# A change to a kernel

A Trainium2 kernel in raw Bass. Each change is traced through the code before it is run; then its result is given, and at the end why.

## The inputs

From the reference program:

~~~python
D_MODEL = 2048
BATCH = 1
SEQ = 256
DEPTH = 2
N_A_LAYERS = DEPTH // 2
N_B_LAYERS = DEPTH - N_A_LAYERS
MEM_LEN = 256
MEM_HEADS = 4
MEM_HEAD_DIM = 128
MEM_WIDTH = MEM_HEADS * MEM_HEAD_DIM
MIX_WIDTH = D_MODEL
POOL_WIDTH = MIX_WIDTH - MEM_WIDTH
POOL_WINDOWS = (2, 4, 8, 16)
N_POOL_GROUPS = len(POOL_WINDOWS)
POOL_GROUP = POOL_WIDTH // N_POOL_GROUPS
DIFF_HEAD_DIM = 64
DIFF_V_DIM = 2 * DIFF_HEAD_DIM
DIFF_HEADS = POOL_WIDTH // DIFF_V_DIM
DIFF_QK_WIDTH = DIFF_HEADS * DIFF_HEAD_DIM
DIFF_V_WIDTH = DIFF_HEADS * DIFF_V_DIM
KV_WIDTH = 2 * DIFF_QK_WIDTH + DIFF_V_WIDTH
ROPE_THETA = 500000.0
ROPE_DIM = DIFF_HEAD_DIM // 4
D_FF = 4 * D_MODEL
Q_BLOCK = 128
EPS = 1e-6
NEG_INF = -1e30
DEPTH_2 = 1
LRU_WIDTH = D_MODEL
LRU_BLOCKS = 16
LRU_BLOCK_DIM = LRU_WIDTH // LRU_BLOCKS
LRU_C = 8.0
CONV_WIDTH = 4
CONV_LEFT = 2
N_HEADS = 16
N_KV_HEADS = 4
HEAD_DIM = 128
GROUP = N_HEADS // N_KV_HEADS
ATTN_WIDTH = N_HEADS * HEAD_DIM
KV_WIDTH_2 = N_KV_HEADS * HEAD_DIM
def setup_inputs(seed=0):
    out = dict(first_inputs(seed))
    for name, value in second_inputs(seed + 1).items():
        if name != "x":
            out[name + "_2"] = value
    return out
def setup_inputs(seed=0):
    import zlib
    import numpy as np
    out = dict(_drawn_inputs(seed))
    spreads = {}
    factors = {'mix_norm': 5.922,
     'mem_norm': 8.0,
     'mem_q_norm': 8.0,
     'mem_k_norm': 8.0,
     'ffn_norm': 3.266,
     'kv_norm': 6.663,
     'k_norm': 8.0,
     'q_norm': 8.0,
     'subln_norm': 63.282,
     'norm_pre_w_2': 10.231,
     'conv_b_2': 16.898,
     'lru_b_r_2': 64.0,
     'lru_b_i_2': 64.0,
     'attn_sink_2': 200.0,
     'norm_post_w_2': 106.059}
    for name, (base, spread) in spreads.items():
        noise = np.random.default_rng([zlib.crc32(name.encode()), seed]).standard_normal(out[name].shape)
        drawn = base * np.exp(spread * noise) if base else spread * noise
        out[name] = __import__('jax').numpy.asarray(drawn.astype(out[name].dtype))
    for name, factor in factors.items():
        out[name] = (out[name] * factor).astype(out[name].dtype)
    return out
~~~

## The kernel

This version passes the check below. Parts that the changes do not touch are left out, as marked.

~~~python
import itertools
import math
from contextlib import ExitStack
import numpy as np
import concourse.bass as bass
from concourse import mybir
P = 128
TOK = 256
TB = TOK // P
D = 2048
NK = D // P
GW = 512
SLAB_K = 2
NSLAB = NK // SLAB_K
SLAB = SLAB_K * GW
RAW = 4
# ... lines 17 to 25 left out
QKW = DH * DK
# ... lines 27 to 38 left out
                  ("mem1", NK), ("pre", NK), ("mq0", 1), ("mq1", 1), ("mk0", 1), ("mk1", 1), ("subln", 1),
                  ("pscale", POOLW // P), ("convw", 4 * LB), ("convb", LB), ("br", 2 * LB), ("bi", 2 * LB),
                  ("lam", 2 * LB)):
    PCOL[_name] = _at
    _at += _n
# ... lines 44 to 49 stand in the diff
NCON = CR2 + 2 * TB * ROPE2
class N:
    def __init__(self, base, coef=0, reg=None):
        self.base, self.coef, self.reg = base, coef, reg
    def __mul__(self, k):
# ... lines 55 to 64 left out
def at(n):
    v = n.v if isinstance(n, N) else n
    assert not isinstance(v, int) or v > 0
    return v
class Group:
    def __init__(self, w, row, col, src, order=None, pieces=None, fold=None):
        self.w, self.row, self.col, self.src, self.fold = w, row, col, src, fold
# ... lines 72 to 74 left out
class Schedule:
# ... lines 76 to 85 left out
        self.info = {}
# ... lines 87 to 91 left out
    def at(self, eng, slab, name, *args):
        self.steps[eng].setdefault(slab, []).append((name, args))
    def weave(self, a, b, first):
        order = [(a, k) for k in first[0]] + [(b, k) for k in first[0]]
        for part in first[1:]:
            order += [(a, k) for k in part] + [(b, k) for k in part]
        assert len(order) == 2 * NSLAB
        for i, (g, k) in enumerate(order):
# ... lines 100 to 108 left out
    def epilogue(self, g, kind, *args, late=False):
        s = self.end(g)
        self.at("act", s + (2 if late else 1), "epi_" + kind, g, *args)
        self.at("dve", s + (3 if late else 1), "epi_" + kind, g, *args)
    def tail(self, slab_pe, slab_split, source, dst, kt, gain=None, lent=None):
# ... lines 114 to 121 left out
    def turned(self, slab_turn, slab_split, source, dst, kt, gain=None, room="u0"):
# ... lines 123 to 130 left out
    def attention(self, j, p):
        for name, off in (("in", 0), ("score", 1), ("pt", 5), ("pv", 6), ("ot", 7)):
            self.at("pe", p + off, "att_" + name, j)
        for name, off in (("qk", 3), ("exp", 4), ("pt", 8), ("hi", 10)):
# ... lines 135 to 137 left out
    def roomy(self, j, p):
        for name, off in (("in", 0), ("score", 1), ("pt", 5), ("pv", 7), ("ot", 9)):
            self.at("pe", p + off, "att_" + name, j)
        for name, off in (("qk", 3), ("exp", 5), ("pt", 8), ("hi", 11)):
# ... lines 142 to 144 left out
    def pair(self, i, p, score, pt):
        for name, at in (("in", p), ("score", score), ("pt", pt)):
            self.at("pe", at, "dif_" + name, i)
        for name, at, *a in (("qk", p + 3), ("exp", score + 4, 0), ("exp", score + 5, 1), ("pt", pt + 3)):
            self.at("act", at, "dif_" + name, i, *a)
        for name, at, a in (("smx", score + 3, 0), ("smx", score + 4, 1), ("prob", score + 5, 0),
                            ("prob", score + 6, 1)):
# ... lines 152 to 169 left out
def plan():
    sc = Schedule()
    S = NSLAB
# ... lines 173 to 188 left out
    sc.groups[q].need[0] = [("tail_lo", sc.tails - 1)]
# ... lines 190 to 215 left out
    def project_out(layer, src, dst, rst_ffn, first_order=None, need=(), woven=None):
# ... lines 217 to 231 left out
    def ffn(layer, rst, a, z, next_rst, next_gain):
        first = sc.group(f"w_ff1{layer}", 0, 0, a)
        sc.fed_late(first)
        sc.loops[first + 1] = dict(layer=layer, tail0=sc.tails, staged0=sc.staged, turn0=sc.turns, rst=rst, a=a, z=z)
        for _ in range(8 * (NCHUNK - 1)):
# ... lines 237 to 268 left out
        return sc.group(w, 0, col, 0, pieces=pieces, fold=fold)
# ... lines 270 to 282 left out
    sc.info.update(mem=(g0, m0), v=(v0, v1, v2), pv=(None, v1, None))
# ... lines 284 to 295 left out
    sc.epilogue(m1, "memv")
# ... lines 297 to 333 left out
    for i, g in enumerate(qs):
        sc.epilogue(g, "store", "u", 5, GW * i, late=True)
# ... lines 336 to 338 left out
    sc.epilogue(k, "store", "k2", 5, 0, late=True)
    sc.epilogue(v, "store", "v2", 5, 0, late=True)
# ... lines 341 to 343 left out
    for i, g in enumerate(ga):
        sc.epilogue(g, "silu", sc.halves, sc.tails, i, 0, late=True)
# ... lines 346 to 349 left out
    for i, g in enumerate(ul):
        sc.epilogue(g, "stage", sc.tails, late=True)
        sc.turned(S * (g + 1) + 4, S * (g + 1) + 12, ("out", g), "ut", 4 * i, room="x")
    gl = [sc.group("w_in_2", 0, D + GW * i, 0) for i in range(4)]
    for i, g in enumerate(gl):
        sc.epilogue(g, "silu", sc.halves, sc.tails, 4, 0, late=True)
# ... lines 356 to 364 left out
    for i, g in enumerate(ml):
        sc.epilogue(g, "sigm", sc.halves, sc.tails, 4, i, late=True)
# ... lines 367 to 380 left out
    for i in range(4):
# ... lines 382 to 388 left out
        sc.epilogue(a, "proj_a", i)
        sc.epilogue(b, "proj_b", sc.tails)
        if i < 3:
            sc.turned(S * (b + 1) + 1, S * (b + 2) + 1, ("out", b), 0, 4 * i, room="kv")
        else:
            sc.tail(S * (b + 1) + 3, S * (b + 1) + 5, ("out", b), 0, 4 * i)
    sc.at("pool", S * (b + 1) + 1, "x_back", a)
    for i in range(4):
        g = sc.group("w_out_2", 0, GW * i, 0)
# ... lines 398 to 404 stand in the diff
    ALU, ACT, AX = mybir.AluOpType, mybir.ActivationFunctionType, mybir.AxisListType
    sc = plan()
    S = NSLAB
    GALL = len(sc.groups)
    ctx = ExitStack()
    with ctx:
        place = {}
        def sb(name, cols, dt=f32):
            at = nc.sbuf_base
            place[name] = (at, at + 4 * cols)
            return ctx.enter_context(nc.sbuf_tensor(name, [P, cols], dt))
        def sem(name):
            return ctx.enter_context(nc.semaphore(name))
        raw = sb("raw", RAW * SLAB)
        whi, wlo = sb("whi", RAW * SLAB, f32r), sb("wlo", RAW * SLAB, f32r)
        sets = [(sb("set0_hi", NK * TOK, f32r), sb("set0_lo", NK * TOK, f32r)),
# ... lines 421 to 426 left out
        qk = sb("qk", 4 * TOK)
# ... lines 428 to 438 left out
        sets.append(tuple(nc.alloc_sbuf_tensor_at(n, [P, NK * TOK], f32r, offset=at[0])
# ... lines 440 to 453 left out
        gpost = u[:, 0:D]
# ... lines 455 to 465 left out
        fin_ss, fin_rs = small[:, 120:128], small[:, 128:130]
        lruc = sb("lruc", 4 * 2 * LB)
        xhs = ob
        acc = [ctx.enter_context(nc.psum_tensor(f"acc{i}", [P, TB * GW], f32)) for i in range(2)]
# ... lines 470 to 476 left out
        def pair_t(i):
            if i in (0, 2, 4):
                return two(stage_b, 2 * TOK)
            return two(qk, 2 * TOK) if i == 1 else tokens(u, POOLW, GW, D)
        def quad_bank(i):
            lent = sc.info["pv"][i]
            return tp if lent is None else acc[lent % 2]
        pair_score, pair_prob = (tp, sd), (prob, prob_b)
        def tail_bank(lent):
# ... lines 486 to 489 left out
            return tp if lent is None else acc[lent % 2]
# ... lines 491 to 501 left out
        ld = [sem(f"slab_loaded{i}") for i in range(RAW)]
        w_hi, w_lo, mm = sem("w_hi"), sem("w_lo"), sem("slab_multiplied")
        out_of = [sem("group_out0"), sem("group_out1")]
        names = ("tail_tp", "tail_hi", "tail_lo", "shuffled", "staged", "x_stat", "rstd_ok", "stage_th",
                 "att_in", "att_qk", "att_score", "att_smx", "att_exp", "att_prob", "att_pt", "att_ptc",
                 "att_pv", "att_o", "att_ot", "att_hi", "att_lo", "dif_in", "dif_qk", "dif_score",
                 "dif_smx", "dif_exp", "dif_prob", "dif_pt", "dif_ptc", "dif_pv", "dif_o",
                 "norm_square", "norm_sum", "rope_gain", "hgain_in",
                 "mk_norm", "mk_tp", "mk_t", "mq_norm", "q_norm", "k_norm", "rope",
# ... lines 511 to 517 stand in the diff
                 "x_out", "x_again", "ga_out", "ga_in", "mg_out", "mg_in", "lw0_in", "lw1_in", "post_in",
                 "out_done")
        sm = {n: sem(n) for n in names}
        block = ctx.enter_context(nc.Block())
        W = {}
        for i in range(2):
            for n in ("w_in", "w_out", "w_mem_kv", "w_ff1", "w_ff2"):
                W[f"{n}{i}"] = A[n][i]
# ... lines 526 to 531 stand in the diff
            return t[:, 0:TB * width].rearrange("p (b n) -> p b n", b=TB)[:, :, lo:lo + n]
        def two(t, n=GW):
            return t[:, 0:TB * n].rearrange("p (b n) -> p b n", b=TB)
        def gout(g):
            g = g if isinstance(g, N) else N(g)
            return out_of[g.base % 2], at(g.half() + 1)
        def headwise(kind, i):
# ... lines 539 to 551 left out
            return [kv[:, 2 * POOLW * b + 2 * QKW + GW * i:2 * POOLW * b + 2 * QKW + GW * (i + 1)]
                    .rearrange("p (h d) -> p h d", d=DV) for b in range(TB)], DV, None, sm["sub_ok"]
# ... lines 554 to 561 left out
        def loads(g, s):
            per = S // RAW
            pieces = [i for i, info in enumerate(sc.groups) if info.pieces]
            more = per * len([i for i in pieces if i < g.base])
            if g.base in pieces:
                more += s // RAW + 1
            return g * per + (s // RAW + 1 + more * (SLAB_K - 1))
        def segments():
            g = 0
            while g < GALL:
# ... lines 572 to 585 left out
        def source_ready(eng, src):
            kind = src[0]
            if kind == "mem":
                eng.wait_ge(sm[f"mem{src[1]}_in"], 16)
            elif kind == "mem1":
                eng.wait_ge(sm["mem2b_in" if src[1] % 2 else "mem2a_in"], at(16 * (src[1] // 2 + 1)))
            elif kind == "sub":
                eng.wait_ge(sm["sub_ok"], at(src[1] + 1))
            elif kind == "x0":
                eng.wait_ge(sm["x_in"], 16)
            elif kind == "x":
                s, n = gout(src[2])
                eng.wait_ge(s, n)
            elif kind == "out":
                s, n = gout(src[1])
                eng.wait_ge(s, n)
            elif kind == "staged":
                eng.wait_ge(sm["staged"], at(src[1] + 1))
        def source_rows(src, b):
            kind = src[0]
            if kind == "mem1":
                return mkv[:, TB * GW * (src[1] % 2) + GW * b:][:, 0:GW]
            if kind == "sub":
                return kv[:, 2 * POOLW * b + 2 * QKW + GW * src[1]:][:, 0:GW]
            if kind == "mem":
                return mem[:, D * b + GW * src[1]:][:, 0:GW]
            if kind in ("x", "x0", "x1"):
                return x[:, D * b + GW * src[1]:][:, 0:GW]
            return stage_b[:, GW * b:GW * (b + 1)]
        def source_tile(src, j, b):
            return source_rows(src, b)[:, P * j:P * (j + 1)]
        @block.sync
        def _(sp):
            def slab(g, s, w, row, col, k, pieces=None):
                n = g * S + s
                if n.base >= RAW:
                    sp.wait_ge(w_lo, at(n + (1 - RAW)))
                k = k * SLAB_K * P
                rows = (row + k).v
                dst = raw[:, (s % RAW) * SLAB:(s % RAW + 1) * SLAB]
                if isinstance(rows, int):
                    src = w[rows:rows + SLAB_K * P, :]
                else:
                    src = w[bass.ds(rows, SLAB_K * P), :]
                if pieces:
                    src = src[:, 0:2 * QKW].rearrange("(t p) (m c) -> p t m c", p=P, m=2)
                    dst = dst.rearrange("p (t m c) -> p t m c", t=SLAB_K, m=2)
                    for k in range(SLAB_K):
                        sp.dma_start(dst[:, k], src[:, k, :, col.base:col.base + GW // 2])\
                            .then_inc(ld[s % RAW], 16)
                else:
                    c = col.v
                    src = src[:, c:c + GW] if isinstance(c, int) else src[:, bass.ds(c, GW)]
                    sp.dma_start(dst.rearrange("p (t n) -> p t n", t=SLAB_K),
                                 src.rearrange("(t p) n -> p t n", p=P)).then_inc(ld[s % RAW], 16)
            def memory(i):
                sp.dma_start(tokens(mem, GW * i, GW, D),
                             A["mem"][0].rearrange("(b p) n -> p b n", p=P)[:, :, GW * i:GW * (i + 1)])\
                    .then_inc(sm[f"mem{i}_in"], 16)
            for kind, g, info in segments():
                if kind == "group":
                    for s in range(S):
                        if g == 0 and s < D // GW:
                            memory(s)
                        of, k, _, _ = sc.slab_of(g, s)
                        of = sc.groups[of]
                        slab(N(g), s, W[of.w], N(of.row), N(of.col), k, of.pieces)
                else:
                    with sp.Fori(0, NCHUNK - 1) as c:
                        cc = N(0, 1, c)
                        for k, (w, r, col, _) in enumerate(loop_groups(info, cc)):
# ... lines 657 to 667 stand in the diff
            pool.wait_ge(sm["mem3_in"], 16)
            dma(x[:].rearrange("p (b n) -> p b n", b=TB),
                A["x"][0].rearrange("(b p) n -> p b n", p=P)).then_inc(sm["x_in"], 16)
            for w, at_ in enumerate((RQN, RKN)):
                for half in range(2):
# ... lines 673 to 696 left out
            def gate_store(i, g):
                pool.wait_ge(*gout(g))
# ... lines 699 to 705 left out
            def merge_store(i, g):
                pool.wait_ge(*gout(g))
                dma(mg_dram[:, 2 * GW * i:2 * GW * (i + 1)], stage_b[:]).then_inc(sm["mg_out"], 16)
            def merge_load(i, a):
# ... lines 710 to 712 left out
                else:
                    s, n = gout(a - 1)
# ... lines 715 to 718 left out
            def lru_w(n):
# ... lines 720 to 722 left out
                for k, w in enumerate(("lru_w_r_2", "lru_w_i_2")):
                    dma(dst[:, :, k, :], A[w][0, :, n].rearrange("d i j -> i d j"))\
                        .then_inc(sm[f"lw{n % 2}_in"], 16)
            def x_back(a):
                pool.wait_ge(mm, at(S * (a + 1)))
                pool.wait_ge(sm["x_out"], 16)
                dma(x[:], x_dram).then_inc(sm["x_again"], 16)
                dma(gpost, A["post"]).then_inc(sm["post_in"], 16)
# ... lines 731 to 743 left out
            for g, info in list(sc.loops.items()) + [(GALL + 1, None)]:
# ... lines 745 to 751 left out
        def _(act):
            A_ = nc.scalar.activation
            chain = [0]
            def link(ins):
                chain[0] += 1
                ins.then_inc(sm["act_step"], 1)
                act.wait_ge(sm["act_step"], chain[0])
            def hi(g, s, fold=None):
                n = g * S + s
                act.wait_ge(ld[s % RAW], at(loads(g, s) * 16))
                if n.base >= RAW:
                    act.wait_ge(mm, at(n + (1 - RAW)))
                c = slice((s % RAW) * SLAB, (s % RAW + 1) * SLAB)
                if fold is None:
                    A_(whi[:, c], raw[:, c], ACT.Copy).then_inc(w_hi, 1)
                    return
                for t, c in rows_of(s):
                    ins = A_(whi[:, c], raw[:, c], ACT.Copy, scale=gain_of(fold, SLAB_K * s + t))
                ins.then_inc(w_hi, 1)
            def acc_of(g):
                g = g if isinstance(g, N) else N(g)
                act.wait_ge(mm, at(sc.end(g.base) if g.reg is None else g * S + S))
# ... lines 774 to 815 left out
            def epi_tanh(g, n, tails, stored, merged):
                act.wait_ge(sm["rstd_ok"], 6)
                act.wait_ge(*gout(g - 1))
                a, _ = acc_of(g)
# ... lines 820 to 823 left out
            def epi_last(g, i):
                a, _ = acc_of(g)
                for b in range(TB):
                    ins = A_(qk[:, GW * b:GW * (b + 1)], a[:, GW * b:GW * (b + 1)], ACT.Square,
                             accum_out=fin_ss[:, 4 * b + i:4 * b + i + 1])
                ins.then_inc(sm["ysq_ok"], 1)
# ... lines 830 to 844 left out
            def norm_square(kind, i, g, n):
                if g is None:
                    act.wait_ge(sm["dif_o"], i + 1)
                else:
                    act.wait_ge(*gout(g))
                if n:
                    act.wait_ge(sm["norm_sum"], n)
                views, d, _, _ = headwise(kind, i)
# ... lines 853 to 903 left out
            def att_exp(j):
                act.wait_ge(sm["att_smx"], at(j + 1))
                _, nmx, den, _ = stats[0]
                if j < B2J:
                    for r in range(4):
                        ins = A_(prob[:, TOK * r:TOK * (r + 1)], sd[:, TOK * r:TOK * (r + 1)], ACT.Exp,
                                 bias=nmx[:, r:r + 1], scale=query_scales(j)[:, r // 2, r % 2:r % 2 + 1],
                                 accum_out=den[:, r:r + 1])
# ... lines 912 to 918 left out
            def att_pt(j):
                act.wait_ge(sm["att_pt"], at(j + 1))
                A_(qk[:], sd[:], ACT.Copy).then_inc(sm["att_ptc"], 1)
            def dif_qk(i):
# ... lines 923 to 925 left out
                for m in range(2):
                    c = slice(2 * TOK * m, 2 * TOK * (m + 1))
                    ins = A_(qk[:, c], sd[:, c], ACT.Copy, scale=hgain[:, m:m + 1])
                ins.then_inc(sm["dif_qk"], 1)
            def dif_exp(i, hh):
                act.wait_ge(sm["dif_smx"], 2 * i + hh + 1)
                _, nmx, den, _ = stats[hh]
                for r in range(4):
                    pr = causal(pair_prob[hh], r)
                    ins = A_(pr, pr, ACT.Exp, bias=nmx[:, r:r + 1], scale=pair_scales(i, hh)[:, r // 2, r % 2:r % 2 + 1],
                             accum_out=den[:, r:r + 1])
                ins.then_inc(sm["dif_exp"], 1)
            def dif_pt(i):
                act.wait_ge(sm["dif_pt"], i + 1)
                A_(pair_t(i)[:, :, 0:3 * P], two(tp, 2 * TOK)[:, :, 0:3 * P], ACT.Copy).then_inc(sm["dif_ptc"], 1)
            def dif_out(i):
                act.wait_ge(sm["dif_pv"], i + 1)
                o = tokens(kv, 2 * QKW + GW * i, GW, 2 * POOLW)
                A_(o.rearrange("p b (h d) -> p h b d", d=DV),
# ... lines 945 to 947 left out
            def att_hi(j):
                act.wait_ge(sm["att_ot"], at(j + 1))
                kt = att_dst(j)
                A_(sets[1][0][:, TOK * kt:TOK * (kt + 2)], sd[:, 0:2 * TOK], ACT.Copy).then_inc(sm["att_hi"], 1)
            def pool_mid(i):
                act.wait_ge(sm["pool_mix"], at(i + 1))
                A_(qk[:, 0:PGT * TOK], sd[:, 0:PGT * TOK], ACT.Copy).then_inc(sm["pool_mid"], 1)
            def pool_hi(i):
                act.wait_ge(sm["pool_mm"], at(i + 1))
                for t in range(PGT):
                    kt = PGT * i + t
                    c = PCOL["pscale"] + kt
                    ins = A_(sets[1][0][:, TOK * kt:TOK * (kt + 1)], sd[:, TOK * t:TOK * (t + 1)], ACT.Copy,
                             scale=par[:, c:c + 1])
                ins.then_inc(sm["pool_hi"], 1)
            def gates(n):
# ... lines 964 to 967 left out
                for d in range(2):
                    for k in range(2):
                        c = (2 + k) * 2 * LB + LB * d + n
                        o = (2 * k + d) * TOK
                        ins = A_(prob[:, o:o + TOK], sd[:, (2 * d + k) * TOK:(2 * d + k + 1) * TOK],
                                 ACT.Tanh, bias=lruc[:, c:c + 1], scale=0.5)
                link(ins)
                for d in range(2):
                    th = prob[:, d * TOK:(d + 1) * TOK]
                    c, m = LB * d + n, 2 * LB + LB * d + n
                    A_(qk[:, d * TOK:(d + 1) * TOK], th, ACT.Exp,
                       bias=lruc[:, m:m + 1], scale=lruc[:, m:m + 1])
                    ins = A_(qk[:, (2 + d) * TOK:(3 + d) * TOK], th, ACT.Tanh,
                             bias=lruc[:, c:c + 1], scale=lruc[:, c:c + 1])
                ins.then_inc(sm["gates_ok"], 1)
            def root(n):
                act.wait_ge(sm["lru_sq"], n + 1)
                A_(addend, addend, ACT.Sqrt, scale=0.25).then_inc(sm["lru_root"], 1)
            def lru_hi(n):
                act.wait_ge(sm["lru_ok"], at(n + 1))
                A_(sets[2][0][:, TOK * n:TOK * (n + 1)], scan[:, 0:TOK], ACT.Copy).then_inc(sm["lru_hi"], 1)
            def lambda_exps():
                act.wait_ge(sm["lamx_ok"], 1)
                A_(lamv[:, 2:4], lamv[:, 0:2], ACT.Exp).then_inc(sm["lame_ok"], 1)
                A_(lruc[:, 6 * LB:8 * LB], lruc[:, 0:2 * LB], ACT.Exp, scale=-1.0).then_inc(sm["lexp_ok"], 1)
# ... lines 993 to 1010 left out
            for kind, g, info in segments():
# ... lines 1012 to 1015 left out
                else:
                    with act.Fori(0, NCHUNK - 1) as c:
                        cc = N(0, 1, c)
                        for k in range(8):
                            for s in range(S):
# ... lines 1021 to 1023 left out
                                if s == 1 and 1 <= k < 4:
                                    n = cc * 3 + (info["turn0"] + k - 1)
                                    tail(cc * 4 + (info["tail0"] + k - 1), info["z"], 4 * (k - 1), None, ("turned", n, "u0"))
                                if s == 1 and k < 4:
                                    epi_relu2(cc * 8 + (g + k - 1), info["rst"], q, t)
# ... lines 1029 to 1034 stand in the diff
            chain = [0]
            def link(ins):
                chain[0] += 1
                ins.then_inc(sm["dve_step"], 1)
                dve.wait_ge(sm["dve_step"], chain[0])
            def lo(g, s, fold=None):
                dve.wait_ge(w_hi, at(g * S + (s + 1)))
                if fold is not None:
                    for t, c in rows_of(s):
                        ins = V.scalar_tensor_tensor(out=wlo[:, c], in0=raw[:, c], scalar=gain_of(fold, SLAB_K * s + t),
                                                     in1=whi[:, c].bitcast(f32), op0=ALU.mult, op1=ALU.subtract)
                    ins.then_inc(w_lo, 1)
                    return
                c = slice((s % RAW) * SLAB, (s % RAW + 1) * SLAB)
                V.tensor_tensor(wlo[:, c], raw[:, c], whi[:, c].bitcast(f32), ALU.subtract).then_inc(w_lo, 1)
            def acc_of(g):
                g = g if isinstance(g, N) else N(g)
                dve.wait_ge(mm, at(sc.end(g.base) if g.reg is None else g * S + S))
                return acc[g.base % 2], out_of[g.base % 2]
            def rms(dst, ssq, n, count):
                v, h = small[:, 130:130 + count], small[:, 146:146 + count]
                i32 = mybir.dt.int32
                link(V.tensor_scalar(v, ssq, 1.0 / n, EPS, ALU.mult, ALU.add))
                link(V.tensor_scalar(h.bitcast(i32), v.bitcast(i32), 1, None, ALU.logical_shift_right))
                link(V.tensor_scalar(dst.bitcast(i32), h.bitcast(i32), -1.0, float(0x5F3759DF), ALU.mult,
                                     ALU.add))
                for k in range(3):
                    link(V.tensor_tensor(h, dst, v, ALU.mult))
                    link(V.scalar_tensor_tensor(out=h, in0=h, scalar=-0.5, in1=dst, op0=ALU.mult, op1=ALU.mult))
                    ins = V.scalar_tensor_tensor(out=dst, in0=h, scalar=1.5, in1=dst, op0=ALU.add, op1=ALU.mult)
                    if k < 2:
                        link(ins)
                return ins
            def epi_add(g, col):
                a, done = acc_of(g)
                xs = tokens(x, col, GW, D)
                V.tensor_tensor(xs, two(a), xs, ALU.add).then_inc(done, 1)
            def epi_relu2(g, k, q, tails):
                dve.wait_ge(*gout(g))
# ... lines 1074 to 1081 left out
            def epi_silu(g, n, tails, stored, merged):
# ... lines 1083 to 1085 left out
                link(V.tensor_scalar(stage_a[:], stage_a[:], 1.0, None, ALU.add))
                for b in range(TB):
                    c = slice(GW * b, GW * (b + 1))
# ... lines 1089 to 1091 left out
            def epi_sigm(g, n, tails, stored, merged):
                dve.wait_ge(sm["stage_th"], at(n + 1))
                stage_b_free(tails, stored, merged)
                V.tensor_scalar(stage_b[:], stage_a[:], 0.5, 0.5, ALU.mult, ALU.add).then_inc(out_of[g % 2], 1)
# ... lines 1096 to 1099 left out
            def epi_proj_b(g, tails):
# ... lines 1101 to 1103 left out
                V.tensor_tensor(stage_b[:], stage_b[:], stage_a[:], ALU.add).then_inc(done, 1)
            def x_rstd(k):
                dve.wait_ge(sm["x_stat"], at(4 * (k + 1)))
                link(V.tensor_reduce(rstd[k], sumsq[k].rearrange("p (b n) -> p b n", b=TB), AX.X, ALU.add))
                if k == 5:
                    link(rms(rstd[k], rstd[k], D, TB))
                    V.tensor_scalar(half_rstd, rstd[k], 0.5, None, ALU.mult).then_inc(sm["rstd_ok"], 1)
                else:
                    rms(rstd[k], rstd[k], D, TB).then_inc(sm["rstd_ok"], 1)
            def tail(t, dst, kt, gain, lent=None):
# ... lines 1114 to 1134 left out
                h, l = sets[dst]
# ... lines 1136 to 1165 left out
            def norm_sum(kind, i, g, n):
                _, d, _, _ = headwise(kind, i)
# ... lines 1168 to 1171 left out
            def norm_root(kind, i, g, n):
                _, d, _, told = headwise(kind, i)
# ... lines 1174 to 1190 left out
            def norm_rope(kind, i, g, n):
                views, _, table, told = headwise(kind, i)
# ... lines 1193 to 1225 left out
            def rope2(where, i, g):
                dve.wait_ge(*gout(g))
# ... lines 1228 to 1234 left out
            def att_smx(j):
# ... lines 1236 to 1238 left out
                mx, nmx, _, _ = stats[0]
# ... lines 1240 to 1262 left out
            def att_prob(j):
                dve.wait_ge(sm["att_exp"], at(j + 1))
                _, _, den, rden = stats[0]
# ... lines 1266 to 1268 left out
            def dif_smx(i, hh):
# ... lines 1270 to 1274 left out
                mx, nmx, _, _ = stats[hh]
# ... lines 1276 to 1287 left out
            def dif_prob(i, hh):
                dve.wait_ge(sm["dif_exp"], 2 * i + hh + 1)
                _, _, den, rden = stats[hh]
# ... lines 1291 to 1336 left out
            def lru_const():
                pad = ut.rearrange("p (n t) -> p n t", t=UTW)
                V.memset(pad[:, :, 0:2], 0.0)
                V.memset(pad[:, :, UTW - 1:UTW], 0.0).then_inc(sm["ut_pad"], 1)
            def conv(n):
                dve.wait_ge(sm["tail_hi"], at(sc.info["ut"] + n // 4 + 1))
                dve.wait_ge(sm["tail_lo"], sc.info["ut"] + n // 4 + 1)
                dve.wait_ge(sm["ut_pad"], 1)
# ... lines 1345 to 1382 left out
            def lru_lo(n):
                dve.wait_ge(sm["lru_hi"], at(n + 1))
                h, l = sets[2]
                c = slice(TOK * n, TOK * (n + 1))
                V.tensor_tensor(l[:, c], scan[:, 0:TOK], h[:, c].bitcast(f32), ALU.subtract)\
                    .then_inc(sm["lru_lo"], 1)
            def lambda_sums():
# ... lines 1390 to 1397 left out
                V.tensor_reduce(lamv[:, 0:2], ob[:, 0:2 * DK].rearrange("p (n d) -> p n d", d=DK), AX.X, ALU.add)
# ... lines 1399 to 1403 left out
                V.tensor_tensor(lruc[:, 0:w], lruc[:, 0:w], lam, ALU.max).then_inc(sm["lamx_ok"], 1)
            def lambda_done():
                dve.wait_ge(sm["lame_ok"], 1)
                link(V.tensor_tensor(lamv[:, 2:3], lamv[:, 3:4], lamv[:, 2:3], ALU.subtract))
                link(V.tensor_scalar(lamv[:, 2:3], lamv[:, 2:3], -LAM_INIT, None, ALU.add))
            def softplus(part):
# ... lines 1410 to 1412 left out
                if part == 0:
                    dve.wait_ge(sm["lexp_ok"], 1)
                    link(V.tensor_scalar(s, e, 2.0, None, ALU.add))
# ... lines 1416 to 1418 left out
                    link(V.tensor_scalar(pl, s2, 1.0 / 19, 1.0 / 17, ALU.mult, ALU.add))
                for k in ((15, 13, 11, 9), (7, 5, 3, 1))[part]:
                    link(V.tensor_tensor(pl, pl, s2, ALU.mult))
                    link(V.tensor_scalar(pl, pl, 1.0 / k, None, ALU.add))
# ... lines 1423 to 1426 left out
                link(V.scalar_tensor_tensor(out=pl, in0=pl, scalar=2.0, in1=s, op0=ALU.mult, op1=ALU.add))
# ... lines 1428 to 1433 left out
            def epi_last(g, i):
                if i == 0:
                    dve.wait_ge(sm["post_in"], 16)
                dve.wait_ge(sm["ysq_ok"], i + 1)
                a, done = acc_of(g)
                for b in range(TB):
                    ins = V.tensor_tensor(y[:, D * b + GW * i:D * b + GW * (i + 1)], a[:, GW * b:GW * (b + 1)],
                                          gpost[:, GW * i:GW * (i + 1)], ALU.mult)
# ... lines 1442 to 1458 left out
            for kind, g, info in segments():
# ... lines 1460 to 1463 left out
                else:
                    with dve.Fori(0, NCHUNK - 1) as c:
                        cc = N(0, 1, c)
                        for k in range(8):
                            for s in range(S):
# ... lines 1469 to 1477 left out
                                if s == 5 and k == 3:
                                    tail(t, info["z"], 4 * k, None)
                                if s == 1 and k >= 4:
                                    a, done = acc_of(cc * 8 + (g + k - 1))
# ... lines 1482 to 1498 stand in the diff
                if begins:
                    if of.base >= 2:
                        pe.wait_ge(out_of[of.base % 2], at(of.half()))
                    if of.reg is None and of.base in sc.lent:
                        pe.wait_ge(sm["tail_lo"], sc.lent[of.base])
                h, l = sets[src]
                for t in range(SLAB_K):
                    kt = k * SLAB_K + t
                    c = slice((s % RAW) * SLAB + GW * t, (s % RAW) * SLAB + GW * (t + 1))
                    for b in range(TB):
                        tok = slice(TOK * kt + P * b, TOK * kt + P * (b + 1))
                        first, last = begins and t == 0, ends and t == SLAB_K - 1
                        o = a[:, GW * b:GW * (b + 1)]
                        T.matmul(o, h[:, tok], whi[:, c], start=first, stop=False)
                        T.matmul(o, h[:, tok], wlo[:, c], start=False, stop=False)
                        ins = T.matmul(o, l[:, tok], whi[:, c], start=False, stop=last)
                ins.then_inc(mm, 1)
            def tail(t, src, lent=None):
                t = t if isinstance(t, N) else N(t)
                tp = tail_bank(lent)
                source_ready(pe, src)
                if lent == "sd":
                    pe.wait_ge(sm["dif_smx"], 2 * NPAIR)
                elif lent is not None:
                    pe.wait_ge(*gout(lent))
                if at_least_one(t):
                    pe.wait_ge(sm["tail_lo"], at(t))
                for j in range(4):
                    for b in range(TB):
                        o = TOK * j + P * b
                        ins = T.transpose(tp[:, o:o + P], source_tile(src, j, b), ident)
                ins.then_inc(sm["tail_tp"], 1)
            def mk_tp(l):
# ... lines 1532 to 1534 left out
                for h in range(MH):
                    for b in range(TB):
                        o = TOK * h + P * b
                        ins = T.transpose(sd[:, o:o + P], mkv[:, GW * b + MD * h:][:, 0:MD], ident)
                ins.then_inc(sm["mk_tp"], 1)
            def att_in(j):
                if j:
                    pe.wait_ge(sm["att_lo"], at(j))
                if j < B2J:
# ... lines 1544 to 1546 left out
                    for h in range(2):
                        for b in range(TB):
                            c = D * b + POOLW + MD * (2 * (j % 2) + h)
                            ins = T.transpose(sd[:, (2 * h + b) * P:(2 * h + b + 1) * P], u[:, c:c + MD], ident)
                else:
                    i = j - B2J
                    pe.wait_ge(sm["rope"], 5)
                    for h in range(2):
                        for b in range(TB):
                            c = D * b + HD2 * (2 * i + h)
                            T.transpose(sd[:, (2 * h + b) * P:(2 * h + b + 1) * P], u[:, c:c + HD2], ident)
                    for b in range(TB):
                        c = GW * b + HD2 * (i // 2)
                        ins = T.transpose(sd[:, (4 + b) * P:(5 + b) * P], mkv[:, c:c + HD2], ident)
                ins.then_inc(sm["att_in"], 1)
            def att_score(j):
                pe.wait_ge(sm["att_qk"], at(j + 1))
                for r in range(4):
# ... lines 1565 to 1567 left out
                    else:
                        k = qk[:, 4 * P:6 * P]
                    ins = T.matmul(sd[:, TOK * r:TOK * (r + 1)], qk[:, P * r:P * (r + 1)], k, start=True, stop=True)
                ins.then_inc(sm["att_score"], 1)
            def att_pt(j):
                pe.wait_ge(sm["att_prob"], at(j + 1))
                for o in range(8):
                    ins = T.transpose(sd[:, P * o:P * (o + 1)], prob[:, P * o:P * (o + 1)], ident)
                ins.then_inc(sm["att_pt"], 1)
            def att_pv(j):
                pe.wait_ge(sm["att_ptc"], at(j + 1))
                pe.wait_ge(*gout((sc.info["mem"][j // (MH // 2)] if j < B2J else sc.info["k2"]) + 1))
                for r in range(4):
                    for k in range(2):
# ... lines 1582 to 1585 left out
                        ins = T.matmul(sd[:, P * r:P * (r + 1)], qk[:, (2 * r + k) * P:(2 * r + k + 1) * P],
                                       mkv[:, c:c + P], start=k == 0, stop=k == 1)
                ins.then_inc(sm["att_pv"], 1)
            def dif_in(i):
# ... lines 1590 to 1596 left out
                for m in range(2):
                    for b in range(TB):
# ... lines 1599 to 1601 left out
                        T.transpose(sd[:, o:o + P], u[:, cq:cq + P], ident)
                        ins = T.transpose(sd[:, 4 * P + o:5 * P + o], kv[:, ck:ck + P], ident)
                ins.then_inc(sm["dif_in"], 1)
            def dif_score(i):
# ... lines 1606 to 1612 left out
                for r in range(4):
                    kc = 4 * P + 2 * P * (r // 2)
                    for hh in range(2):
                        of = slice(DK * hh, DK * (hh + 1))
                        ins = T.matmul(causal(pair_score[hh], r), qk[of, P * r:P * (r + 1)],
                                       qk[of, kc:kc + P * (r % 2 + 1)], start=True, stop=True)
                ins.then_inc(sm["dif_score"], 1)
            def dif_pt(i):
                pe.wait_ge(sm["dif_prob"], 2 * i + 2)
                for hh in range(2):
                    for o in range(3):
                        c = 2 * TOK * hh + P * o
                        ins = T.transpose(tp[:, c:c + P], pair_prob[hh][:, P * o:P * (o + 1)], ident)
                ins.then_inc(sm["dif_pt"], 1)
            def dif_pv(i):
                pe.wait_ge(sm["dif_ptc"], 2 * i + 2)
                pe.wait_ge(*gout(sc.info["v"][i]))
                for h in range(4):
                    pt = pair_t(2 * i + h // 2)[:, h % 2]
                    for b, k, first, last in ((0, 0, True, True), (1, 0, True, False), (1, 1, False, True)):
# ... lines 1633 to 1635 left out
                        ins = T.matmul(quad_bank(i)[:, t:t + P], pt[:, o:o + P], kv[:, c:c + DV], start=first,
                                       stop=last)
                ins.then_inc(sm["dif_pv"], 1)
            def att_ot(j):
                pe.wait_ge(sm["att_o"], at(j + 1))
                for r in range(4):
                    ins = T.transpose(sd[:, P * r:P * (r + 1)], ob[:, P * r:P * (r + 1)], ident)
                ins.then_inc(sm["att_ot"], 1)
            def pool_mix(i, g):
# ... lines 1645 to 1648 left out
                s, n = gout(g)
                pe.wait_ge(s, n)
                s, n = gout(g - 1)
                pe.wait_ge(s, n)
                for t in range(PGT):
                    for b in range(TB):
                        c = D * b + PG * i + P * t
                        m = (TB * i + b) * TOK
                        ins = T.matmul(sd[:, TOK * t:TOK * (t + 1)], u[:, c:c + P], poolm[:, m:m + TOK],
                                       start=b == 0, stop=b == TB - 1)
                ins.then_inc(sm["pool_mix"], 1)
            def pool_mm(i):
# ... lines 1661 to 1663 left out
                for o in range(PGT):
                    for k in range(PGT):
                        ins = T.matmul(sd[:, TOK * o:TOK * (o + 1)], w[:, PG * k + P * o:PG * k + P * (o + 1)],
                                       qk[:, TOK * k:TOK * (k + 1)], start=k == 0, stop=k == PGT - 1)
                ins.then_inc(sm["pool_mm"], 1)
            def gates(n):
# ... lines 1670 to 1674 left out
                for d in range(2):
                    for k in range(2):
                        o = 2 * d + k
                        w = lw[:, ((n % 2) * 4 + o) * P:((n % 2) * 4 + o + 1) * P]
                        ins = T.matmul(sd[:, TOK * o:TOK * (o + 1)], w, xhs[:, TOK * (n % 2):TOK * (n % 2 + 1)],
# ... lines 1680 to 1685 left out
                for name, args in sc.steps["pe"].get(slab, ()):
                    steps[name](*args)
            pe.wait_ge(sm["ident_in"], 16)
            run(-1)
# ... lines 1690 to 1695 stand in the diff
                        slab(N(g), s, N(of), k, sc.groups[of].src, begins, ends)
                        run(S * g + s)
                else:
                    with pe.Fori(0, NCHUNK - 1) as c:
                        cc = N(0, 1, c)
                        for k, (w, r, col, src) in enumerate(loop_groups(info, cc)):
                            for s in range(S):
# ... lines 1703 to 1706 left out
                                slab(of, s, of, s, src, s == 0, s == S - 1)
                                if s == 3 and k == 3:
                                    tail(cc * 4 + (info["tail0"] + k), ("staged", cc * 4 + (info["staged0"] + k)))
def constants():
# ... lines 1711 to 1713 left out
    tok = np.arange(TOK)
    q = (np.arange(P)[:, None, None] + P * np.arange(TB)[None, :, None])
    key = tok[None, None, :]
# ... lines 1717 to 1719 left out
    for col, half in ((CR1, ROPE1), (CR2, ROPE2)):
        inv = (f(THETA) ** (-(np.arange(half, dtype=f) * f(2)) / f(2 * half))).astype(f)
        ang = (tok.astype(f)[:, None] * inv[None, :]).astype(f).astype(np.float64)
# ... lines 1723 to 1726 left out
    for i, w in enumerate(WINDOWS):
        src, dst = tok[:, None], tok[None, :]
        pm[i] = np.where((src <= dst) & (src > dst - w), f(1) / np.minimum(dst + 1, w).astype(f), f(0))
# ... lines 1730 to 1732 left out
def packed(inputs):
    def tiles(a):
        return np.asarray(a).reshape(-1, P).T
# ... lines 1736 to 1750 left out
def kernel(**inputs):
# ... lines 1752 to 1759 left out
    arrays.update(const=const, poolm=poolm, par=par, row=row,
                  post=np.tile(inputs["norm_post_w_2"][0][None, :], (P, 1)))
    nc = bacc.Bacc("TRN2", target_bir_lowering=False, num_devices=1)
    args, sent = {}, {}
    for n, a in arrays.items():
        sent["in_" + n] = np.ascontiguousarray(a)
        args[n] = nc.dram_tensor("in_" + n, a.shape, mybir.dt.from_np(a.dtype), kind="ExternalInput").ap()
# ... lines 1767 to 1769 left out
~~~

## The check

Each version is built for the chip and then run in the instruction-level simulator with its race detector on. The run must end, and the outputs must be finite and agree with the reference within bounds. A version can fail by a data race, a semaphore race, a deadlock, NaN or inf, wrong values, a read of memory that it has not written, or a refusal by the build. The simulator fills memory that was never written with NaN and refuses most reads of bytes that still belong to an earlier tile. The race detector takes semaphore waits and drains, with what follows from them, as order. Queue order serves between TensorE's matmuls and transposes, except in the row-tile case below; on another engine it does not order a compute instruction's write after an earlier compute instruction's read, whatever the distance. It also counts as data races, when nothing orders them, two engines on one PSUM bank and 32-partition quadrant, reads included; two matmuls from different row tiles of one tiling mode into one bank and quadrant; and two Pool instructions in which different Q7 cores both read or both write the same 16 partitions, the cores being counted from each operand's start partition. A wait on an engine's compute instruction covers its earlier compute instructions. Most reads of SBUF or PSUM bytes last written under another tensor's name are refused, padding included.

## Change 1, to the kernel above

~~~diff
--- before.py
+++ after.py
@@ -44,6 +44,7 @@
 NPAR = _at
 RKN, RQN, RSINK, RLAM = 0, DK, 2 * DK, 2 * DK + H2
 NROW = RLAM + 4 * DK
+FINAL = ((0, 0, 2 * GW), (0, 2 * GW, 2 * GW), (1, 0, 2 * GW), (1, 2 * GW, GW), (1, 3 * GW, GW))
 CID, CCAUS, CBAND = 0, P, P + 3 * P
 CR1 = CBAND + 2 * TOK
 CR2 = CR1 + 2 * TB * ROPE1
@@ -398,7 +399,8 @@
         if i == 0:
             sc.groups[g].need[0] = [("tail_lo", sc.tails - 1)]
             sc.groups[g].need[S - 2] = [("tail_lo", sc.tails)]
-        sc.epilogue(g, "last", i)
+        if i < 3:
+            sc.epilogue(g, "last", i)
     return sc
 def build(nc, A, out):
     f32, f32r = mybir.dt.float32, mybir.dt.float32r
@@ -511,7 +513,7 @@
                  "pool_mix", "pool_mid", "pool_mm", "pool_hi", "pool_lo",
                  "conv_ok", "gates_pe", "gates_ok", "lru_sq", "lru_root", "lru_ok",
                  "lru_hi", "lru_lo", "lruc_ok", "lexp_ok",
-                 "sub_ok", "lamx_ok", "lame_ok", "dve_step", "act_step", "ysq_ok", "fin_ok", "ut_pad",
+                 "sub_ok", "lamx_ok", "lame_ok", "dve_step", "act_step", "ysq_ok", "half_out", "fin_ok", "ut_pad",
                  "mem0_in", "mem1_in", "mem2_in", "mem3_in", "x_in", "ident_in",
                  "con_in", "par_in", "row_in", "pm_in", "pw0_in",
                  "pw1_in", "mem2a_in", "mem2b_in",
@@ -526,6 +528,11 @@
         W["w_kv"] = A["w_kv"]
         for n in ("w_in_2", "w_proj_a_2", "w_proj_b_2", "w_out_2"):
             W[n] = A[n][0]
+        def last_half(eng, b):
+            if b == 0:
+                eng.wait_ge(sm["half_out"], 1)
+            else:
+                eng.wait_ge(mm, S * GALL)
         def rows_of(s):
             return [(t, slice((s % RAW) * SLAB + GW * t, (s % RAW) * SLAB + GW * (t + 1))) for t in range(SLAB_K)]
         def tokens(t, lo, n, width):
@@ -657,11 +664,10 @@
                             for s in range(S):
                                 slab(cc * 8 + (g + k), s, W[w], r, col, s)
             o = out[0].rearrange("(b p) n -> p b n", p=P)
-            for i in range(2 * TB):
-                b, c = i // 2, D // 2 * (i % 2)
-                sp.wait_ge(sm["fin_ok"], at(i + 1))
-                sp.dma_start(o[:, b, c:c + D // 2], y[:, D * b + c:D * b + c + D // 2]).then_inc(sm["out_done"], 16)
-            sp.wait_ge(sm["out_done"], 16 * 2 * TB)
+            for i, (b, c, n) in enumerate(FINAL):
+                sp.wait_ge(sm["fin_ok"], i + 1)
+                sp.dma_start(o[:, b, c:c + n], y[:, D * b + c:D * b + c + n]).then_inc(sm["out_done"], 16)
+            sp.wait_ge(sm["out_done"], 16 * len(FINAL))
         @block.gpsimd
         def _(pool):
             dma = nc.gpsimd.dma_start
@@ -1029,6 +1035,10 @@
                                 if s == 5 and k == 3:
                                     tail(t, info["z"], 4 * k, None)
             run(S * GALL + 1)
+            for b in range(TB):
+                last_half(act, b)
+                A_(qk[:, GW * b:GW * (b + 1)], acc[(GALL - 1) % 2][:, GW * b:GW * (b + 1)], ACT.Square,
+                   accum_out=fin_ss[:, 4 * b + 3:4 * b + 4]).then_inc(sm["ysq_ok"], 1)
         @block.vector
         def _(dve):
             V = nc.vector
@@ -1482,17 +1492,42 @@
                                     xs = tokens(x, GW * (k - 4), GW, D)
                                     V.tensor_tensor(xs, two(a), xs, ALU.add).then_inc(done, 1)
             run(S * GALL + 1)
-            dve.wait_ge(*gout(GALL - 1))
-            link(V.tensor_reduce(fin_rs, fin_ss.rearrange("p (b n) -> p b n", b=TB), AX.X, ALU.add))
-            link(rms(fin_rs, fin_rs, D, TB))
             dve.wait_ge(sm["x_again"], 16)
-            for i in range(2 * TB):
-                b, c = i // 2, slice(D // 2 * i, D // 2 * (i + 1))
-                V.scalar_tensor_tensor(out=y[:, c], in0=y[:, c], scalar=fin_rs[:, b:b + 1], in1=x[:, c],
-                                       op0=ALU.mult, op1=ALU.add).then_inc(sm["fin_ok"], 1)
+            for b in range(TB):
+                last_half(dve, b)
+                c = 3 * GW
+                V.tensor_tensor(y[:, D * b + c:D * b + c + GW], acc[(GALL - 1) % 2][:, GW * b:GW * (b + 1)],
+                                gpost[:, c:c + GW], ALU.mult)
+                dve.wait_ge(sm["ysq_ok"], 4 + b)
+                link(V.tensor_reduce(fin_rs[:, b:b + 1], fin_ss[:, 4 * b:4 * b + 4], AX.X, ALU.add))
+                link(rms(fin_rs[:, b:b + 1], fin_rs[:, b:b + 1], D, 1))
+                for _, c, n in FINAL[2 * b:2 * b + 2 + b]:
+                    c = slice(D * b + c, D * b + c + n)
+                    V.scalar_tensor_tensor(out=y[:, c], in0=y[:, c], scalar=fin_rs[:, b:b + 1], in1=x[:, c],
+                                           op0=ALU.mult, op1=ALU.add).then_inc(sm["fin_ok"], 1)
         @block.tensor
         def _(pe):
             T = nc.tensor
+            def products(a, src, s, k, b, first, last):
+                h, l = sets[src]
+                for t in range(SLAB_K):
+                    kt = k * SLAB_K + t
+                    c = slice((s % RAW) * SLAB + GW * t, (s % RAW) * SLAB + GW * (t + 1))
+                    tok = slice(TOK * kt + P * b, TOK * kt + P * (b + 1))
+                    o = a[:, GW * b:GW * (b + 1)]
+                    T.matmul(o, h[:, tok], whi[:, c], start=first and t == 0, stop=False)
+                    T.matmul(o, h[:, tok], wlo[:, c], start=False, stop=False)
+                    ins = T.matmul(o, l[:, tok], whi[:, c], start=False, stop=last and t == SLAB_K - 1)
+                return ins
+            def last_slabs(g, src):
+                for b in range(TB):
+                    for s in range(S - RAW, S):
+                        pe.wait_ge(w_lo, S * g + s + 1)
+                        ins = products(acc[g % 2], src, s, s, b, False, s == S - 1)
+                        if b:
+                            ins.then_inc(mm, 1)
+                    if b == 0:
+                        ins.then_inc(sm["half_out"], 1)
             def slab(g, s, of, k, src, begins, ends):
                 pe.wait_ge(w_lo, at(g * S + (s + 1)))
                 a = acc[of.base % 2]
@@ -1690,6 +1725,9 @@
             for kind, g, info in segments():
                 if kind == "group":
                     for s in range(S):
+                        if g == GALL - 1 and s == S - RAW:
+                            last_slabs(g, info.src)
+                            break
                         for name, count in info.need.get(s, ()):
                             pe.wait_ge(sm[name], at(count))
                         of, k, begins, ends = sc.slab_of(g, s)
~~~

### Trace

1. Hunks in order.
 - `FINAL`: five output pieces (block, column, width).
 - `plan`: the "last" epilogue goes only to w_out groups i = 0..2.
 - `names`: new semaphore `half_out`.
 - `last_half(eng, b)`: waits `half_out` >= 1 for b = 0, `mm` >= S*GALL for b = 1.
 - sync: five stores, gated by `fin_ok` 1..5, then `out_done` 80.
 - scalar tail: two Square reads of `acc[(GALL-1)%2]` into `qk`, with `fin_ss` columns 3 and 7 and `ysq_ok`.
 - vector tail: per b, multiply from acc into `y`, wait `ysq_ok`, reduce, `rms`, final pieces.
 - tensor: `products`, `last_slabs`; the last group leaves its loop at s = S - RAW = 4.

2. Does the PE hang in `last_slabs`? S = 16/2 = 8, so it covers s = 4..7. For b = 0, s = 7 it waits `w_lo` >= 8g+8. Scalar `hi` of that slab waits `mm` >= n+1-4 = 8g+4, which the ordinary slabs 0..3 have given. The load into raw waits `w_lo` >= 8g+4, also available. All four ring slots stay live through b = 1, and no slab follows to overwrite them. No cycle appears.

3. Counts of `mm`: slabs 0..3 give 8g+4. The b = 0 pass gives none and the b = 1 pass gives four, so the final value is 8(g+1) = S*GALL. `half_out` rises once, after s = 7 of b = 0. Both are incremented only by the PE. The `break` skips `run(S*g+4..7)` and `need` for those slabs. The printed w_out needs belong to i = 0 only, and the last printed PE tail sits in the first w_out group. Other steps there would be in omitted lines.

4. Accumulation: slabs 0..3 opened both halves with start at slab 0; `products` is called with `first` False, so it adds. The acc tensor is 1024 fp32 per partition, 4 KiB: b = 0 fills one 2 KiB bank and b = 1 the next. The PE writing half 1 while half 0 is read therefore touches different banks. Each half receives its s = 4..7 terms in the old order.

5. Is the last group's accumulator free at its start? `slab` at s = 0 waits `out_of[of.base % 2]`, covering group GALL-3, whose "last" epilogue (i = 1) remains. The removed `done` of group GALL-1 was waited for by `gout(GALL - 1)`, which is removed too. No printed line waits for it afterwards.

6. Scalar writes to `qk`: the previous writer is `epi_last` for i = 2, issued in the last group before `hi` of its slab 7. That `hi` raises `w_hi`, vector `lo` raises `w_lo`, the PE waits on it and then raises `half_out`. The new Square waits on that, so the overwrite is ordered. The two new Squares use disjoint halves of `qk`, and `fin_ss` columns 3 and 7 are disjoint.

7. Who orders the two readers of half 0? Scalar: `last_half(act, 0)` waits `half_out` >= 1, then Square reads `acc[(GALL - 1) % 2][:, 0:512]`. Vector: after `x_again`, `last_half(dve, 0)` waits `half_out` >= 1, then `V.tensor_tensor(y[...], acc[(GALL-1)%2][:, 0:512], gpost...)`. The vector wait `dve.wait_ge(sm["ysq_ok"], 4 + b)` stands after that tensor_tensor, not in front of it. Both engines thus leave on one PE event and read one bank on all 128 partitions.

8. Could an earlier wait still give the order? The last `ysq_ok` wait before this read is `i + 1` = 3, for group i = 2; the Square for half 0 supplies the fourth. `x_again` is a DMA completion from much earlier. In the other direction, the scalar tail waits only for `half_out` or `mm`, which depend on vector work up to `lo` of slab 7, before this tensor_tensor. Neither read precedes the other by any wait.

9. Comparison with the printed old path: vector `epi_last` has `dve.wait_ge(sm["ysq_ok"], i + 1)` before touching acc, so scalar finished its Squares first. The new tail moved that wait behind the multiply. The Trainium skill's PSUM page counts ScalarE read against VectorE read on one bank and quadrant as a collision, whether the bytes are the same or not, with wrong data for the readers. The check counts reads as well.

10. Half 1 by hand: both engines wait `mm` >= S*GALL. Vector has also passed `ysq_ok` >= 4, which covers Square 0 only; Square 1 raises it to 5 and is awaited after the multiply. The second bank has the same unordered pair.

11. Remaining places. `ysq_ok` waits 4 and 5 match the fourth and fifth increments (3 from epilogues, 2 new), all scalar. `FINAL[2*b:2*b+2+b]` is [0:2] and [2:5], five `fin_ok` increments; widths sum to 2048 for each block. The `y` multiply is followed by linked vector steps whose waits cover it before y is read. `rms` with count 1 uses small 130 and 146, clear of `fin_rs` 128..129, and its last instruction is linked. `gpost` was awaited through `post_in` at i = 0. The multiply has one PSUM input and an SBUF one, which is legal.

12. Weighing: counts, slots and accumulation close, and no hang shows. The fault is the scalar Square and vector multiply reading the same PSUM bank with no order between them, at b = 0 first and again at b = 1. It does not depend on values, and the wait that formerly separated the readers now comes too late. The forecast is a data race in the form of a PSUM bank conflict.

Verdict before the run: it fails with a data race (chance of passing: 3 in 100).

### Result

The version failed with a data race.

~~~text
PsumBankConflict: PSUM bank conflict (core 0): Activation READ(acc1) and the earlier DVE READ(acc1) both use PSUM bank 2, partitions 0-31, and nothing orders them: the earlier instruction is DVE instruction #2381 and engine Activation is only synchronized with DVE instructions through #2380.
Prior Instruction I-11728 : DVE TensorTensor wait:S[half_out]>=1 out=[dt.float32@kv_set+1536:[[6144, 128], [1, 512]]] in=[dt.float32@acc1_set:[[1024, 128], [1, 512]], dt.float32@u_set+1536:[[4096, 128], [1, 512]]] op=AluOpType.mult 
Current Instruction I-7483 : ACT Activation wait:S[half_out]>=1 out=[dt.float32@qk_set:[[1024, 128], [1, 512]], dt.float32@small_set+123:[[178, 128], [1, 1]]] in=[dt.float32@acc1_set:[[1024, 128], [1, 512]], 0, 1, 0] func=ActivationFunctionType.Square  update:S[ysq_ok]++1
~~~

## Trying a fix

Step 7 found it: the message's two `half_out` >= 1 readers of acc1, bank 2, are the `tensor_tensor` (DVE #2381) and the Square; Activation is synchronized only through #2380. Half 1 repeats it (step 10). The repair moves the `ysq_ok` wait ahead of both multiplies.

~~~diff
--- before.py
+++ after.py
@@ -1496,8 +1496,8 @@
             for b in range(TB):
                 last_half(dve, b)
+                dve.wait_ge(sm["ysq_ok"], 4 + b)
                 c = 3 * GW
                 V.tensor_tensor(y[:, D * b + c:D * b + c + GW], acc[(GALL - 1) % 2][:, GW * b:GW * (b + 1)],
                                 gpost[:, c:c + GW], ALU.mult)
-                dve.wait_ge(sm["ysq_ok"], 4 + b)
                 link(V.tensor_reduce(fin_rs[:, b:b + 1], fin_ss[:, 4 * b:4 * b + 4], AX.X, ALU.add))
                 link(rms(fin_rs[:, b:b + 1], fin_rs[:, b:b + 1], D, 1))
~~~

The waits for 4 and 5 now put each Square before the multiply on its bank, in both halves. No count changes, and the Squares wait only for the PE, so no cycle arises. The reduce still follows the same wait, and its link covers the multiply before `y` is read. What remains is a fault hidden behind the first one, perhaps in the early `half_out` release or the skipped PE steps; the printed lines show none. Chance of passing: 90 in 100.

The patched version passed the check.

The pass confirms that the moved wait orders the two readers in both halves; the patched version was not run on a chip. It cures the fault and adds no order beyond what one bank requires. It gives up the overlap of each half's Square with its own multiply, while the early release of half 0 through `half_out` stays. No other printed place needs mending.

## Why change 1 failed

The rule is in the check's description and in the Trainium skill's PSUM page: two engines' accesses to one bank and quadrant, reads included, collide on a chip when they happen at the same time, and the check counts them as a data race when nothing orders them. Before the change, `epi_last` protected these reads with `dve.wait_ge(sm["ysq_ok"], i + 1)` ahead of its multiply. The page's measurements of ScalarE-read with VectorE-read show the error and wrong data, so a chip can return wrong data when the reads overlap.

The trace in hindsight. The forecast was right in kind and in place. Step 7 decided it, and step 8 closed the escape: the last earlier `ysq_ok` wait is 3, and the b = 0 Square supplies the fourth increment. Step 10's second pair was not reported by the failing run; the patched version orders it with the same moved wait, at 5. Its pass shows no fault, in the simulator, at the places that steps 2 to 6 and 11 walk through. Step 3 rests partly on omitted steps, and step 5 speaks of printed lines only; the message bears out step 8 for half 0.

To carry over. When a change lets one event release two engines' accesses to the same PSUM bank and quadrant, reads included, check that some wait, direct or through other engines, makes one access follow the completion of the other; such a wait must stand before the later access, not after it.
